# A change to a kernel

A Trainium2 kernel in Tile for eight cores. Each change is traced through the code before it is run; then its result is given, and at the end why.

## The inputs

From the reference program:

~~~python
D_MODEL = 2048
BATCH = 1
SEQ = 512
DEPTH = 1
N_META = 16
CONV_K = 4
GDN_HEADS = 8
GDN_DK = 128
GDN_DV = 128
GDN_CHUNK = 64
GLA_HEADS = 4
GLA_DK = 128
GLA_DV = 256
GLA_CHUNK = 16
GLA_GATE_RANK = 16
GLA_GATE_NORMALIZER = 16.0
GDN_QK = GDN_HEADS * GDN_DK
GDN_V = GDN_HEADS * GDN_DV
GLA_QK = GLA_HEADS * GLA_DK
GLA_V = GLA_HEADS * GLA_DV
MIX_WIDTH = GDN_V + GLA_V
D_FF = -(-8 * D_MODEL // (3 * 256)) * 256
IN_SPLITS = (2 * GDN_QK + GDN_V, GDN_V, GDN_HEADS, GDN_HEADS, GLA_QK, GLA_QK, GLA_V, GLA_V, GLA_GATE_RANK)
D_IN = sum(IN_SPLITS)
IN_OFFSETS = tuple(int(i) for i in np.cumsum(IN_SPLITS)[:-1])
NORM_EPS = 1e-6
kernel_name = "hybrid_gdn_gla_meta_block"
_first_inputs = setup_float32
_narrow_inputs = setup_float32
~~~

The reference program's inputs, by name, type and shape, before any split over the cores:

~~~text
x: bfloat16 [1, 512, 2048]
meta_tokens: bfloat16 [16, 2048]
attn_norm_w: bfloat16 [1, 2048]
w_in: bfloat16 [1, 2048, 7200]
gdn_conv_w: bfloat16 [1, 4, 3072]
gdn_a_log: bfloat16 [1, 8]
gdn_dt_bias: bfloat16 [1, 8]
gdn_norm_w: bfloat16 [1, 128]
gla_gate_w2: bfloat16 [1, 16, 512]
gla_gate_b: bfloat16 [1, 512]
gla_norm_w: bfloat16 [1, 256]
w_out: bfloat16 [1, 2048, 2048]
ffn_norm_w: bfloat16 [1, 2048]
w_gate: bfloat16 [1, 2048, 5632]
w_up: bfloat16 [1, 2048, 5632]
w_down: bfloat16 [1, 5632, 2048]
final_norm_w: bfloat16 [2048]
~~~

## The kernel

This version passes the check below. Parts that the changes do not touch are left out, as marked.

~~~python
from concourse import mybir
import concourse.bass as bass
F32, BF, U16 = mybir.dt.float32, mybir.dt.bfloat16, mybir.dt.uint16
ALU = mybir.AluOpType
AF = mybir.ActivationFunctionType
ALL = ("core_a", "core_b", "hbm")
QUAD = ("core_a", "core_b")
GROUPS = [list(range(8))]
def input_shard_spec():
    return {
        "gdn_a_log": (None, ALL),
        "gdn_dt_bias": (None, ALL),
        "gla_gate_w2": (None, None, QUAD),
        "gla_gate_b": (None, QUAD),
        "ffn_norm_w": (None, ALL),
        "final_norm_w": (ALL,),
        "w_out": (None, None, ALL),
        "w_gate": (None, None, ALL),
        "w_up": (None, None, ALL),
        "w_down": (None, None, ALL),
    }
def kernel(tc, ins, outs):
    nc = tc.nc
    V, A, P, T = nc.vector, nc.scalar, nc.gpsimd, nc.tensor
    EPS = 1e-6
# ... lines 26 to 28 left out
    HALF = [(0, 272), (272, 256)]
    CH = [[0, 1, 2], [3, 4]]
    import contextlib
    es = contextlib.ExitStack()
    with es:
# ... lines 34 to 39 left out
        def sb(shape, dt, name, tag=None):
            return cst.tile(shape, dt, name=name, tag=tag or name)
        TWO = set("gX osq vn0 vn1 Tm0 TTm0 Tm1 TTm1".split())
        CM = set("xr sc se ss ft1 ft2".split())
        ALIAS = {"ot1": "gkd", "l2ln": "gab", "gs1": "gab", "silu01": "silu00", "silu11": "silu10", "gE2": "gng", "l2sq": "ss", "l2ex": "ss"}
# ... lines 45 to 48 left out
        def tmp(shape, dt, tag, bufs=None):
            tg = ALIAS.get(tag, tag)
            if tg in CM:
                return cm.tile(shape, dt, name=tag, tag=tg, bufs=2)
            return wk.tile(shape, dt, name=tag, tag=tg, bufs=bufs or (2 if tg in TWO else 1))
        def pt(shape, tag, dt=F32):
            return ps.tile(shape, dt, name=tag, tag=tag, bufs=2)
        def pj(shape, dt=F32):
            return pt(shape, "pj", dt)
        def pl(shape, dt=F32):
            return pt(shape, "pl", dt)
        act = A.activation
        def rsqrt(dst, src, scale, ln, post=None):
            act(ln, src, AF.Ln, scale=scale, bias=eps_t[0 : src.shape[0]])
            if post is None:
                act(dst, ln, AF.Exp, scale=-0.5)
            else:
                act(dst, ln, AF.Exp, scale=-0.5, bias=post)
        def sigmoid(x, n):
            c = tmp([128, n], BF, "sc")
            V.tensor_scalar_max(c[:], x, -40.0)
            e = tmp([128, n], F32, "se")
            act(e[:], c[:], AF.Exp, scale=-1.0)
            act(e[:], e[:], AF.Ln, bias=1.0)
            s = tmp([128, n], BF, "ss")
            act(s[:], e[:], AF.Exp, scale=-1.0)
            return s
        x_all = sb([128, 16 * 640], BF, "x_all", "xs")
        x_sb = [x_all[:, 2048 * t : 2048 * t + 2048] for t in range(4)]
        xm = sb([128, 2048], BF, "xm", "w_gr")
# ... lines 79 to 86 left out
        S = nc.sync
        S.dma_start(out=rowsA[:], in_=ins["attn_norm_w"][0].rearrange("(k p) -> k p", p=128))
        S.dma_start(out=x_sb[0][:], in_=xin[:, 0])
        for i in range(3):
            A.dma_start(out=rows[4 * i : 4 + 4 * i], in_=ins["gdn_conv_w"][0, :, bass.ds(pid * 128 + 1024 * i, 128)])
        S.dma_start(out=xm[112:128], in_=ins["meta_tokens"][:, :])
        S.dma_start(out=x_sb[1][:], in_=xin[:, 1])
        A.dma_start(out=rows[12:13], in_=ins["gdn_norm_w"][:, :])
        A.dma_start(out=rows[13:15], in_=ins["gla_norm_w"][0].rearrange("(k p) -> k p", p=128))
        A.dma_start(out=rows[15:17], in_=ins["ffn_norm_w"][0].rearrange("(k p) -> k p", p=128))
        A.preload_act_table_set("natural_log_exp_and_others")
        def load_w(name, off, width=128):
            t = sb([128, 16, width], BF, name)
            S.dma_start(out=t[:], in_=w_in[:, :, off])
            return t
        w_k = load_w("w_k", bass.ds(pid * 128 + 1024, 128))
        S.dma_start(out=w_s[:, :, 0:16], in_=w_in[:, :, 7184:7200])
        S.dma_start(out=w_s[:, :, 16:32], in_=w_in[:, :, 4096:4112])
        S.dma_start(out=sc2[:, 0:1], in_=ins["gdn_a_log"][0:1, 0:1].broadcast_to([128, 1]))
        S.dma_start(out=sc2[:, 1:2], in_=ins["gdn_dt_bias"][0:1, 0:1].broadcast_to([128, 1]))
        S.dma_start(out=x_sb[2][:], in_=xin[:, 2])
        S.dma_start(out=x_sb[3][:], in_=xin[:, 3])
        w_q = load_w("w_q", bass.ds(pid * 128, 128))
        w_v = load_w("w_v", bass.ds(pid * 128 + 2048, 128))
        S.dma_start(out=w2[0:16], in_=ins["gla_gate_w2"][0])
        S.dma_start(out=w2[16:17], in_=ins["gla_gate_b"][:, :])
# ... lines 113 to 115 left out
        w_z = load_w("w_z", bass.ds(pid * 128 + 3072, 128))
        w_gr = load_w("w_gr", bass.ds(lh * 256 + 6160, 256), 256)
        x_own = sb([128, 4, 256], BF, "x_own")
        S.dma_start(out=x_own[:], in_=xin[:, :, bass.ds(pid * 256, 256)])
        fw = sb([128, 256], BF, "fw")
        S.dma_start(out=fw[:], in_=ins["final_norm_w"][:].unsqueeze(0).broadcast_to([128, 256]))
        w_o = sb([128, 16, 256], BF, "w_o")
        S.dma_start(out=w_o[:], in_=ins["w_out"][0].rearrange("(k p) c -> p k c", p=128))
# ... lines 124 to 127 left out
        def load_gate_up():
            t = sb([128, 16, 640], BF, "w_u", "xs")
            for k in range(4):
                S.dma_start(out=w_g[k][:], in_=gsrc[:, 4 * k : 4 * k + 4, 0:640])
                S.dma_start(out=t[:, 4 * k : 4 * k + 4], in_=usrc[:, 4 * k : 4 * k + 4, 0:640])
            return t
        def load_wgu():
            t = sb([128, 16, 2, 64], BF, "w_gu", "junk")
            S.dma_start(out=t[:, :, 0], in_=gsrc[:, :, 640:704])
            S.dma_start(out=t[:, :, 1], in_=usrc[:, :, 640:704])
            return t
        def load_wd(after):
            src = ins["w_down"][0].rearrange("(r q) c -> q r c", r=8)
            for k in range(6):
                t = sb([128, 8, 256], BF, f"w_d{k}", ("w_q", "w_k", "w_v", "w_z", "w_gk", "w_gq")[k])
                kp = 128 if k < 5 else 64
                if k == 5:
                    V.memset(t[64:128], 0.0)
                ld = S.dma_start(out=t[0:kp], in_=src[128 * k : 128 * k + kp])
                tc.add_manual_dep(ld.ins, after.name, mybir.DependencyInfo(mybir.DependencyClass.Sync, mybir.DependencyReason.DATA), reason="keep the exchange's DMA path free")
                w_d.append(t)
        ones_b = sb([128, 128], BF, "ones_b")
        V.memset(ones_b[:], 1.0)
        ident = sb([128, 128], BF, "ident")
        def sel(out, in_, op, base, cm, pattern):
            P.affine_select(out=out, in_=in_, pattern=pattern, compare_op=op, fill=0.0, base=base, channel_multiplier=cm)
        sel(ident[:], ones_b[:], ALU.is_equal, 0, 1, [[-1, 128]])
        U_b = sb([128, 128], BF, "U_b")
        SL_b = sb([128, 128], BF, "SL_b")
        SU_b = sb([128, 128], BF, "SU_b")
        Mc = sb([128, 9, 128], BF, "Mc")
        vmask = sb([128, 3], F32, "vmask")
        LEV = (64, 32, 16, 8, 4, 2, 1)
        bd = {1: ident, 128: ones_b}
        ML, MU = {}, {}
        def late_consts():
            sel(U_b[:], ones_b[:], ALU.is_ge, 0, -1, [[1, 128]])
            sel(SL_b[:], ones_b[:], ALU.is_gt, 0, 1, [[-1, 128]])
            P.tensor_sub(SU_b[:], U_b[:], ident[:])
            for s_ in (2, 4, 8, 16, 32, 64):
                t = sb([128, 128], BF, f"bd{s_}")
                v = t[:].rearrange("p (b s) -> p b s", s=s_)
                o = ones_b[:].rearrange("p (b s) -> p b s", s=s_)
                nb = 128 // s_
                sel(v, o, ALU.is_ge, 0, 1, [[-s_, nb], [0, s_]])
                sel(v, v, ALU.is_ge, s_ - 1, -1, [[s_, nb], [0, s_]])
                bd[s_] = t
            for h in (1, 2, 4, 8, 16, 32, 64):
                d = sb([128, 128], BF, f"dd{h}", "ddt" if h < 8 else None)
                P.tensor_sub(d[:], bd[2 * h][:], bd[h][:])
                u = sb([128, 128], BF, f"mu{h}")
# ... lines 179 to 181 left out
            for l, h in enumerate(LEV):
                mv = Mc[:, l].rearrange("p (b t h) -> p b t h", t=2, h=h)
                sl = SL_b[:].rearrange("p (b t h) -> p b t h", t=2, h=h)
                ub = U_b[:].rearrange("p (b t h) -> p b t h", t=2, h=h)
                bh = bd[h][:].rearrange("p (b t h) -> p b t h", t=2, h=h)
                for t, src in ((0, sl), (1, ub)):
                    P.tensor_mul(mv[:, :, t], src[:, :, t], bh[:, :, t])
            P.tensor_copy(Mc[:, 7], U_b[:])
            P.tensor_copy(Mc[:, 8], SL_b[:])
            P.memset(vmask[:], 1.0)
            sel(vmask[:, 0:1], vmask[:, 0:1], ALU.is_gt, 16, -1, [[0, 1]])
        eps_t = sb([128, 1], F32, "eps_t")
        V.memset(eps_t[:], EPS)
        lq_t = sb([128, 1], F32, "lq_t")
        import math
        V.memset(lq_t[:], -0.5 * math.log(128.0))
        wz = sb([128, 512], BF, "wz", "raw0")
        V.memset(wz[:], 0.0)
        pw_ = ps.tile([128, 512], F32, name="warm", tag="g1", bufs=2)
        for _ in range(12):
            T.matmul(pw_[:], lhsT=wz[:, 0:128], rhs=wz[:], start=True, stop=True)
        pr = pl([128, 16], BF)
        T.transpose(pr[:], rowsA[:], ident[0:16, 0:16])
        vecA = sb([128, 16], F32, "vecA")
        V.tensor_copy(vecA[:], pr[:])
        vec = sb([128, 17], F32, "vec")
        diag = sb([128, 12, 128], BF, "diag")
        def row_consts():
            pr = pl([128, 17], BF)
            T.transpose(pr[:], rows[:], ident[0:17, 0:17])
            V.tensor_copy(vec[:], pr[:])
            for i in (4, 5, 6, 7, 0, 1, 2, 3, 8, 9, 10, 11):
                if i < 4:
                    act(diag[:, i], ident[:], AF.Copy, scale=vec[:, i : i + 1])
                else:
                    V.tensor_scalar_mul(diag[:, i], ident[:], vec[:, i : i + 1])
        nea = sb([128, 1], F32, "nea")
        dtb = sb([128, 1], F32, "dtb")
        ssq = sb([128, 5], F32, "ssq")
        rst = sb([128, 5], F32, "rst")
        rst0 = sb([16, 1], F32, "rst0")
        rb = sb([128, 528], F32, "rb")
        V.memset(ssq[:], 1.0)
        def stats(t):
            src = xm if t == 0 else x_sb[t - 1]
            n = 128
            if t != 1:
                junk = sb([128, 2048], BF, "junk")
                act(junk[0:n], src[:], AF.Square, accum_out=ssq[0:n, t : t + 1])
            else:
                junk = sb([128, 2048], BF, f"junkv{t}", "G2_1" if t < 3 else "xm")
                V.scalar_tensor_tensor(out=junk[0:n], in0=src[:], scalar=1.0, in1=src[:], op0=ALU.mult, op1=ALU.mult, accum_out=ssq[0:n, t : t + 1])
        xT = sb([128, 16, 528], BF, "xT")
        lns = sb([128, 8], F32, "lns")
        def hilo(src, nm):
            n = src.shape[1]
            t = cst.tile([128, 2, n], BF, name=nm, tag=nm)
            V.tensor_copy(t[:, 0], src)
            V.tensor_sub(t[:, 1], src, t[:, 0])
            return t
        def bcast_cols(dst, src, sels, ptile, nm):
            hl = hilo(src, nm)
            p = ptile([128, sum(x.shape[1] for x in sels)])
            o = 0
            for c, x in enumerate(sels):
                n = x.shape[1]
                for t in range(2):
                    T.matmul(p[:, o : o + n], lhsT=hl[:, t, c : c + 1].broadcast_to([128, 128]), rhs=x, start=(t == 0), stop=(t == 1))
                o += n
            A.copy(dst, p[:])
            return hl
        def prep(h):
            c0, n = HALF[h]
            for kt in range(16):
                p = (pl if h or kt % 2 else pj)([128, 384], BF)
                blocks = [xm, x_sb[0], x_sb[1]] if h == 0 else [x_sb[2], x_sb[3]]
                for t, b in enumerate(blocks):
                    T.transpose(p[:, 128 * t : 128 * t + 128], b[:, kt * 128 : kt * 128 + 128], ident[:])
                o = 112 if h == 0 else 0
                if kt % 2:
                    act(xT[:, kt, c0 : c0 + n], p[:, o : o + n], AF.Copy, scale=vecA[:, kt : kt + 1])
                else:
                    V.tensor_scalar_mul(xT[:, kt, c0 : c0 + n], p[:, o : o + n], vecA[:, kt : kt + 1])
            cs = CH[h]
            for t in cs:
# ... lines 267 to 269 left out
            if h == 0:
                hl = bcast_cols(rb[:, 0:272], rst[:, 0:3], [ident[:, 112:128], ident[:], ident[:]], pl, "rhl0")
                p = pl([16, 1])
                for t in range(2):
                    T.matmul(p[:], lhsT=ident[:, 112:128], rhs=hl[:, t, 0:1], start=(t == 0), stop=(t == 1))
                V.tensor_copy(rst0[:], p[:])
            else:
                bcast_cols(rb[:, 272:528], rst[:, 3:5], [ident[:], ident[:]], pl, "rhl1")
        raw = [sb([128, 531], BF, f"raw{i}") for i in range(3)]
        for r_ in raw:
            V.memset(r_[:, 0:3], 0.0)
        gq = sb([128, 272], BF, "gq")
        gk = sb([128, 272], BF, "gk")
        zs = sb([128, 512], BF, "zs")
        rs_ = sb([128, 2, 256], BF, "rs_")
        sT = sb([128, 5, 32], F32, "sT")
# ... lines 286 to 295 left out
        MAINC = [(16, 256), (272, 256)]
        def proj(w, c0, n):
            p = pj([128, n])
            for kt in range(16):
                T.matmul(p[:], lhsT=w[:, kt], rhs=xT[:, kt, c0 : c0 + n], start=(kt == 0), stop=(kt == 15))
            return p
        def padded(t, h):
            if h == 0:
                return [((0, 16), t[:, 0:16]), ((16, 272), t[:, 128:384])]
            return [((0, 256), t[:, 384:640])]
        def proj_small(h):
            chs = CH[h]
            p = pj([128, len(chs), 32])
            for i, c in enumerate(chs):
                m, cs = (16, 0) if c == 0 else (128, 16 + 128 * (c - 1))
                for kt in range(16):
                    T.matmul(p[0:m, i], lhsT=xT[:, kt, cs : cs + m], rhs=w_s[:, kt], start=(kt == 0), stop=(kt == 15))
            o = 1 - h
            if h == 0:
                V.tensor_scalar_mul(sT[0:16, 0], p[0:16, 0], rst0[:])
            c = chs[o]
            V.tensor_mul(sT[:, c : c + 2], p[:, o : o + 2], rst[:, c : c + 2].unsqueeze(2).broadcast_to([128, 2, 32]))
        def low_rank():
            V.tensor_copy(lrs[:, 0], sT[:, 0, 0:16])
            V.tensor_copy(lrs[:, 1:3], sT[:, bass.ds(1 + 2 * hf, 2), 0:16])
            p = pl([16, 3, 128], BF)
            for c in range(3):
                T.transpose(p[:, c], lrs[:, c], ident[:])
            V.tensor_copy(lrT[0:16], p[:].rearrange("p a b -> p (a b)"))
        silu = {}
        def proj_conv(i, h):
            c0, n = HALF[h]
            w = (w_q, w_k, w_v)[i]
            p = proj(w, c0, n)
            V.tensor_mul(raw[i][:, 3 + c0 : 3 + c0 + n], p[:], rb[:, c0 : c0 + n])
            yield
            pc = pt([128, n], "pl" if h and i != 1 else "g1")
            for k in range(4):
                T.matmul(pc[:], lhsT=diag[:, 4 * i + k], rhs=raw[i][:, c0 + k : c0 + k + n], start=(k == 0), stop=(k == 3))
            sg = sigmoid(pc[:], n)
            if i == 2:
                for (a, b), dst in padded(vT, h):
                    V.tensor_mul(dst, sg[:, a:b], pc[:, a:b])
            else:
                s = tmp([128, n], BF, f"silu{i}{h}")
                V.tensor_mul(s[:], sg[:], pc[:])
                silu[i, h] = s
        def l2norm(i, h):
            c0, n = HALF[h]
            dstt = (qT, kT)[i]
            s = silu[i, h]
            sq = tmp([128, n], BF, "l2sq")
            V.tensor_mul(sq[:], s[:], s[:])
            pn = pt([128, n], "pl" if h and i != 1 else "g1")
            T.matmul(pn[:], lhsT=ones_b[:], rhs=sq[:], start=True, stop=True)
            ln = tmp([128, n], F32, "l2ln")
            ex = tmp([128, n], BF, "l2ex")
            rsqrt(ex[:], pn[:], 1.0, ln[:], lq_t[:] if i == 0 else None)
            for (a, b), dst in padded(dstt, h):
                V.tensor_mul(dst, s[:, a:b], ex[:, a:b])
        rbG = sb([128, 272], F32, "rbG")
        rstG = sb([128, 2], F32, "rstG")
        def own_tokens():
            t = sb([128, 16, 272], BF, "xG", "G2_1")
            for a in range(4):
                V.tensor_copy(t[:, 4 * a : 4 * a + 4, 16:272], xT[:, 4 * a : 4 * a + 4, bass.ds(hf * 256 + 16, 256)])
            V.tensor_copy(t[:, :, 0:16], xT[:, :, 0:16])
            V.tensor_copy(rbG[:, 0:16], rb[:, 0:16])
            V.tensor_copy(rbG[:, 16:272], rb[:, bass.ds(hf * 256 + 16, 256)])
            V.tensor_copy(rstG[:], rst[:, bass.ds(hf * 2 + 1, 2)])
            return t
        def projG(w, c0):
            p = pj([128, 272 - c0])
            for kt in range(16):
                T.matmul(p[:], lhsT=w(kt), rhs=xG[:, kt, c0:272], start=(kt == 0), stop=(kt == 15))
            return p
        def proj_gk():
            p = projG(lambda kt: w_gk[:, kt], 0)
            V.tensor_mul(gk[:], p[:], rbG[:])
        def proj_gq():
            p = projG(lambda kt: w_gq[:, kt], 16)
            V.scalar_tensor_tensor(out=gq[:, 16:272], in0=p[:], scalar=128.0**-0.5, in1=rbG[:, 16:272], op0=ALU.mult, op1=ALU.mult)
        vmT = sb([128, 2, 16], BF, "vmT")
        def proj_gv():
            p = pj([128, 2, 16])
            for d in range(2):
                for kt in range(16):
                    T.matmul(p[:, d], lhsT=w_gv[:, kt, 128 * d : 128 * d + 128], rhs=xG[:, kt, 0:16], start=(kt == 0), stop=(kt == 15))
            V.tensor_mul(vmT[:], p[:], rbG[:, 0:16].unsqueeze(1).broadcast_to([128, 2, 16]))
            p = pl([16, 2, 128], BF)
            for d in range(2):
                T.transpose(p[:, d], vmT[:, d], ident[:])
            A.copy(v_gla[0:16, 0], p[:].rearrange("p a b -> p (a b)"))
            for c in (1, 2):
                m = 128
                cs = 16 + 128 * (c - 1)
                p = pj([m, 256])
                for kt in range(16):
                    T.matmul(p[:], lhsT=xG[:, kt, cs : cs + m], rhs=w_gv[:, kt], start=(kt == 0), stop=(kt == 15))
                act(v_gla[0:m, c], p[:], AF.Copy, scale=rstG[:, c - 1 : c])
        def gate(p, rbs, dst, col, after=None):
            x = tmp([128, 256], BF, "xr")
            V.tensor_mul(x[:], p[:], rbs)
            sg = sigmoid(x[:], 256)
            with tc.issue_after(after) if after else contextlib.nullcontext():
                V.scalar_tensor_tensor(out=dst, in0=sg[:], scalar=vec[:, col : col + 1], in1=x[:], op0=ALU.mult, op1=ALU.mult)
        def proj_z(h, after=None):
            m0, mn = MAINC[h]
            gate(proj(w_z, m0, mn), rb[:, m0 : m0 + mn], zs[:, 256 * h : 256 * h + 256], 12, after)
        def proj_gr(d, after=None):
            if True:
                gate(projG(lambda kt: w_gr[:, kt, 128 * d : 128 * d + 128], 16), rbG[:, 16:272], rs_[:, d], 13 + d, after)
        S_f = sb([128, 128], F32, "S_f")
        S_b = sb([128, 128], BF, "S_b")
        V.memset(S_f[:], 0.0)
        V.memset(S_b[:], 0.0)
        SG_f = sb([128, 256], F32, "SG_f")
        SG_m = sb([128, 256], F32, "SG_m")
        SG_b = sb([128, 2, 256], BF, "SG_b")
        SG_x = sb([128, 256], BF, "SG_x")
        flags = sb([128, 4, 2], F32, "flags")
        V.memset(flags[:, :, 0:1], 0.0)
        V.memset(flags[:, :, 1:2], 1.0)
        hfv = sb([128, 2], F32, "hfv")
        V.tensor_copy(hfv[:, 0:1], flags[:, 0, bass.ds(hf, 1)])
        V.tensor_copy(hfv[:, 1:2], flags[:, 0, bass.ds(1 - hf, 1)])
        mx = [sb([128, 256], BF, f"mx{h}") for h in range(2)]
        mxg = sb([128, 2, 256], BF, "mxg")
        def c3(t, n):
            return t.unsqueeze(1).broadcast_to([128, n, 128])
        st = [None, None]
        def gdn_intra(h):
            def at(shape, dt=F32):
                return pt(shape, f"g{h}", dt)
            def tm(shape, dt, tag):
                return tmp(shape, dt, tag + str(h))
            chs = CH[h]
            n = len(chs)
            main = [i for i, c in enumerate(chs) if c > 0]
            sm = tm([128, 8, n], F32, "sm")
            y, m_, sp, g, beta, nbeta = (sm[:, j] for j in range(6))
            vm = vmask[:, 0:n] if h == 0 else vmask[:, 1:3]
            ab = tm([128, n, 2], F32, "absel")
            V.tensor_copy(ab[:, :, 0:1], sT[:, chs[0] : chs[0] + n, bass.ds(pid + 16, 1)])
            V.tensor_copy(ab[:, :, 1:2], sT[:, chs[0] : chs[0] + n, bass.ds(pid + 24, 1)])
            V.tensor_scalar_add(y, ab[:, :, 0], dtb[:])
            V.scalar_tensor_tensor(out=m_, in0=y, scalar=-1.0, in1=y, op0=ALU.mult, op1=ALU.min)
            act(sp, m_, AF.Exp)
            act(sp, sp, AF.Ln, bias=1.0)
            V.scalar_tensor_tensor(out=sp, in0=y, scalar=0.0, in1=sp, op0=ALU.max, op1=ALU.add)
            V.scalar_tensor_tensor(out=g, in0=sp, scalar=nea[:], in1=vm, op0=ALU.mult, op1=ALU.mult)
            act(beta, ab[:, :, 1], AF.Exp, scale=-1.0)
            V.tensor_scalar_add(beta, beta, 1.0)
            V.reciprocal(beta, beta)
            V.tensor_mul(beta, beta, vm)
            V.tensor_scalar_mul(nbeta, beta, -1.0)
            ghl = tm([128, 2, n], BF, "ghl")
            glo = tm([128, n], F32, "glo")
# ... lines 454 to 461 left out
            def gsum(out, lhsT):
                for t in range(2):
                    T.matmul(out.rearrange("p a b -> p (a b)"), lhsT=lhsT, rhs=Gu[:, t].rearrange("p a b -> p (a b)"), start=(t == 0), stop=(t == 1))
# ... lines 465 to 468 left out
            D, DT = tm([128, n, 128], BF, "D"), tm([128, n, 128], BF, "DT")
# ... lines 470 to 473 left out
            pc = at([128, 3, n])
            for j, m in enumerate((U_b, SL_b, ones_b)):
                for t in range(2):
                    T.matmul(pc[:, j], lhsT=m[:], rhs=ghl[:, t], start=(t == 0), stop=(t == 1))
# ... lines 478 to 481 left out
            pg = pl([128, n, 128])
            gsum(pg[:], ones_b[:])
            eg = tm([128, n, 128], BF, "eg")
            act(eg[:], pg[:], AF.Exp)
            qkv_t = {}
            def qkv():
# ... lines 488 to 491 left out
                for i, c in enumerate(chs):
                    T.transpose(pk[:, i], kT[:, 128 * c : 128 * c + 128], ident[:])
                kbg, kd, vb = (tm([128, n, 128], BF, nm) for nm in ("kbg", "kd", "vb"))
                for i in range(n):
# ... lines 496 to 498 left out
                for i, c in enumerate(chs):
                    T.transpose(pv[:, i], vT[:, 128 * c : 128 * c + 128], ident[:])
                for i in range(n):
                    act(vb[:, i], pv[:, i], AF.Copy, scale=beta[:, i : i + 1])
                pqk = pl([128, n, 128])
                for i, c in enumerate(chs):
                    T.matmul(pqk[:, i], lhsT=kT[:, 128 * c : 128 * c + 128], rhs=qT[:, 128 * c : 128 * c + 128], start=True, stop=True)
                QKT = tm([128, n, 128], BF, "QKT")
                V.tensor_mul(QKT[:], pqk[:], DT[:])
                qkv_t.update(qd=qd, kbg=kbg, kd=kd, vb=vb, QKT=QKT)
            if h:
                yield
            pkk = at([128, n, 128])
            for i, c in enumerate(chs):
                kc = kT[:, 128 * c : 128 * c + 128]
                T.matmul(pkk[:, i], lhsT=kc, rhs=kc, start=True, stop=True)
            N = tm([128, n, 128], BF, "N")
            for i in range(n):
                V.scalar_tensor_tensor(out=N[:, i], in0=pkk[:, i], scalar=nbeta[:, i : i + 1], in1=D[:, i], op0=ALU.mult, op1=ALU.mult)
            pnt = at([128, n, 128], BF)
            for i in range(n):
                T.transpose(pnt[:, i], N[:, i], ident[:])
            NT = tm([128, n, 128], BF, "NT")
            A.copy(NT[:], pnt[:])
            B8 = c3(bd[8][:], n)
            P1, P1T = (tm([128, n, 128], BF, nm) for nm in ("P1", "P1T"))
            V.tensor_mul(P1[:], N[:], B8)
            V.tensor_mul(P1T[:], NT[:], B8)
            def mm2(pairs):
                p = at([128, n, 128])
                for i in range(n):
                    for j, (l, r) in enumerate(pairs):
                        T.matmul(p[:, i], lhsT=ident[:] if l is ident else l[:, i], rhs=ident[:] if r is ident else r[:, i], start=(j == 0), stop=(j == len(pairs) - 1))
                return p
            def step_pow(Pm, PmT, nm):
                a, b = mm2([(PmT, Pm)]), mm2([(Pm, PmT)])
                Q, QT = tm([128, n, 128], BF, nm), tm([128, n, 128], BF, nm + "T")
                A.copy(Q[:], a[:])
                V.tensor_copy(QT[:], b[:])
                return Q, QT
            def step_x(X, XT, Pm, PmT, nm):
                a, b = mm2([(ident, X), (PmT, X)]), mm2([(Pm, XT)])
                Q, QT = tm([128, n, 128], BF, nm), tm([128, n, 128], BF, nm + "T")
                A.copy(Q[:], a[:])
                V.tensor_add(QT[:], b[:], XT[:])
                return Q, QT
            if h:
                yield
            else:
                qkv()
            P2, P2T = step_pow(P1, P1T, "P2")
            a, b = mm2([(ident, ident), (ident, P1), (ident, P2), (P1T, P2)]), mm2([(ident, ident), (ident, P1T), (ident, P2T), (P1, P2T)])
            X2, X2T = tm([128, n, 128], BF, "X2"), tm([128, n, 128], BF, "X2T")
            A.copy(X2[:], a[:])
            V.tensor_copy(X2T[:], b[:])
            P4, P4T = step_pow(P2, P2T, "P4")
            Tm, TT = step_x(X2, X2T, P4, P4T, "X")
            for s_ in (8, 16, 32, 64):
                if s_ == 8 and h:
                    yield
                    qkv()
                py = mm2([(NT, Tm)])
                Y = tm([128, n, 128], BF, "Y")
                V.tensor_mul(Y[:], py[:], c3(ML[s_][:], n))
                b, T0 = mm2([(Y, TT)]), TT
                if s_ < 64:
                    a = mm2([(ident, Tm), (TT, Y)])
                    Tm = tm([128, n, 128], BF, "Tm")
                    A.copy(Tm[:], a[:])
                TT = tm([128, n, 128], BF, "TTm")
# ... lines 569 to 574 left out
        def gdn_scan(h):
            def at(shape, dt=F32):
                return pt(shape, f"g{h}", dt)
# ... lines 578 to 581 left out
            for i, c in enumerate(chs):
                pu = at([128, 128])
                T.matmul(pu[:], lhsT=TT[:, i], rhs=vb[:, i], start=True, stop=False)
                T.matmul(pu[:], lhsT=nw[:, i], rhs=S_b[:], start=False, stop=True)
                vn = tmp([128, 128], BF, f"vn{h}")
                A.copy(vn[:], pu[:])
                if c > 0:
                    T.matmul(po[:, 128 * mi : 128 * mi + 128], lhsT=S_b[:], rhs=qd[:, i], start=True, stop=False)
                    T.matmul(po[:, 128 * mi : 128 * mi + 128], lhsT=vn[:], rhs=QKT[:, i], start=False, stop=True)
                    mi += 1
                if c == 4:
                    break
                pS = at([128, 128])
                T.matmul(pS[:], lhsT=kd[:, i], rhs=vn[:], start=True, stop=True)
                V.scalar_tensor_tensor(out=S_b[:], in0=S_f[:], scalar=ec[:, 2, i : i + 1], in1=pS[:], op0=ALU.mult, op1=ALU.add)
                V.scalar_tensor_tensor(out=S_f[:], in0=S_f[:], scalar=ec[:, 2, i : i + 1], in1=pS[:], op0=ALU.mult, op1=ALU.add)
            st[h] = (po, at)
        def gdn_out(h):
            po, at = st[h]
            o_norm([po[:]], 128.0, [zs[:, 256 * h : 256 * h + 256]], [mx[h][:]], at)
        def o_norm(parts, width, gate, dst, at):
            pn = at([128, 256])
            for j, p in enumerate(parts):
                sq = tmp([128, 256], BF, "osq")
                act(sq[:], p, AF.Square)
                T.matmul(pn[:], lhsT=ones_b[:], rhs=sq[:], start=(j == 0), stop=(j == len(parts) - 1))
            ts = []
            for p, g in zip(parts, gate):
                t = tmp([128, 256], BF, f"ot{len(ts)}")
                V.tensor_mul(t[:], p, g)
                ts.append(t)
            ln = tmp([128, 256], F32, "oln")
            rr = tmp([128, 256], BF, "orr")
# ... lines 615 to 619 left out
        def gla():
# ... lines 621 to 635 left out
            def expo(l0, nl):
                p = at([128, nl, 2, 128])
                for i, c in enumerate(mains):
                    T.matmul(p[:, :, i], lhsT=la_t[:, c], rhs=Mc[:, l0 : l0 + nl], start=True, stop=True)
                return p
# ... lines 641 to 646 left out
            for l0 in (0, 2, 4, 6):
                nl = min(2, 7 - l0)
                pe = expo(l0, nl)
                X = tmp([128, 2, 2, 128], BF, "gX", 4)
# ... lines 651 to 660 left out
        def gla_state():
# ... lines 662 to 665 left out
            E = tmp([128, 16], F32, "Em")
# ... lines 667 to 684 left out
        def gla_scores():
# ... lines 686 to 696 left out
            def keep(l0, p):
                for j in range(min(2, 7 - l0)):
                    V.copy_predicated(sc[:], MU[LEV[l0 + j]][:].bitcast(U16).unsqueeze(1).broadcast_to([128, 2, 128]), p[:, j])
            for l0 in (0, 2, 4, 6):
                nl = min(2, 7 - l0)
                X = Xs[l0 // 2]
# ... lines 703 to 705 left out
                    def vv(t):
                        return t.rearrange("p c (b t h) -> p (c b) t h", t=2, h=hh)
# ... lines 708 to 719 left out
        def gla_out():
# ... lines 721 to 730 left out
            for i in range(2):
                for d in range(2):
                    o = pod[:, d, 128 * i : 128 * i + 128]
                    T.matmul(o, lhsT=SG_b[:, i, 128 * d : 128 * d + 128], rhs=qg[:, i], start=True, stop=False)
                    T.matmul(o, lhsT=v_gla[:, 1 + i, 128 * d : 128 * d + 128], rhs=sc[:, i], start=False, stop=True)
            o_norm([pod[:, 0], pod[:, 1]], 256.0, [rs_[:, 0], rs_[:, 1]], [mxg[:, 0], mxg[:, 1]], at)
        def exchange(dst, src, stream, **kw):
            with tc.collective(replica_groups=GROUPS, shared_outs=[dst], sems=1, stream=stream) as cc:
                (recv,) = cc.sems
                inc = cc.remote_dma_broadcast_einops(dst, src, remote_sem=recv, **kw)
                send = next(i for i in reversed(nc.cur_bb.bb.instructions) if i.engine == mybir.EngineType.Pool)
                cc.wait_inc(recv, inc, acquire=[dst])
            return send
        def allgather(dst, src, stream):
            return exchange(dst, src, stream, repeat="R p f -> S p R f")
        def alltoall(dst, src, stream):
            exchange(dst, src, stream, rearrange="R p S f -> S p R f")
        def own_x():
            for j in range(2):
                p = pl([128, 512], BF)
                for t in range(4):
                    T.transpose(p[:, 128 * t : 128 * t + 128], x_own[:, t, 128 * j : 128 * j + 128], ident[:])
                V.tensor_copy(xoT[:, j], p[:])
        def split2(dst, n, s):
            m = s.shape[1]
            V.tensor_copy(dst[:, n : n + m], s)
            V.tensor_sub(dst[:, n + m : n + 2 * m], s, dst[:, n : n + m])
        def outproj(h):
            hft = sb([128, 2, 256], F32, f"hft{h}", "hft")
            sqs = []
            tag = "pj" if h else "g0"
            pp = [pt([128, 256], tag) for _ in range(2)]
            for j in range(2):
                for r in range(8):
                    last = T.matmul(pp[j][:], lhsT=w_o[:, r, 128 * j : 128 * j + 128], rhs=G1d[:, h, r], start=(r == 0), stop=False)
                yield last.ins
            for j in range(2):
                p = pp[j]
                for r in range(4):
                    for d in range(2):
                        last = T.matmul(p[:], lhsT=w_o[:, 8 + 2 * r + d, 128 * j : 128 * j + 128], rhs=G1g[:, 2 * r + h, d], start=False, stop=(r == 3 and d == 1))
                hf_ = hft[:, j]
                V.tensor_add(hf_, p[:], xoT[:, j, 256 * h : 256 * h + 256])
                sq = tmp([128, 256], BF, "xr")[:]
                act(sq, hf_, AF.Square)
                sqs.append(sq)
                V.tensor_scalar_mul(pay[h][:, 256 * j : 256 * j + 256], hf_, vec[:, 15 + j : 16 + j])
                A.copy(hb[h][:, j], hf_)
            pq = pt([128, 2], tag)
            for i in range(2):
                for j in range(2):
                    T.matmul(pq[:, i : i + 1], lhsT=sqs[j][:, 128 * i : 128 * i + 128], rhs=ones_b[:, 0:1], start=(j == 0), stop=(j == 1))
            split2(pay[h], 512, pq[:])
            yield last.ins
        def ffn_norm(h):
            s, r, ln = (sb([128, 2], F32, f"{nm}{h}") for nm in ("fss", "frs", "fln"))
            first = V.tensor_reduce(out=s[:], in_=G2[h][:, :, 512:516].rearrange("p r (a c) -> p c r a", a=2), axis=mybir.AxisListType.XY, op=ALU.add)
            rsqrt(r[:], s[:], 1.0 / 2048, ln[:])
            bcast_cols(rb2[h], r[:], [ident[:], ident[:]], pj, f"fhl{h}")
            return first.ins
        def gateup(h):
            g = G2[h]
            def pf(shape):
                return pt(shape, ("g0", "g1")[h])
            def mm(p, w):
                last = None
                for kt in range(16):
                    i = T.matmul(p, lhsT=w(kt), rhs=g[:, kt // 2, 256 * (kt % 2) : 256 * (kt % 2) + 256], start=(kt == 0), stop=(kt == 15))
                    last = i if kt == 3 else last
                return last.ins
            V.memset(actt[h][64:128, 0], 0.0)
            for j, ct in enumerate((5, 0, 1, 2, 3, 4)):
                t1, t2 = tmp([128, 256], BF, "ft1"), tmp([128, 256], BF, "ft2")
                pg_ = pf([128, 256])
                if ct < 5:
                    last = mm(pg_[:], lambda kt: w_g[kt // 4][:, kt % 4, 128 * ct : 128 * ct + 128])
                    V.tensor_mul(t1[:], pg_[:], rb2[h])
                    yield last
                    pu_ = pf([128, 256])
                    mm(pu_[:], lambda kt: w_u[:, kt, 128 * ct : 128 * ct + 128])
                    s1 = sigmoid(t1[:], 256)
                    V.tensor_mul(s1[:], s1[:], t1[:])
                    V.tensor_mul(t2[:], pu_[:], rb2[h])
                    V.tensor_mul(actt[h][:, j], s1[:], t2[:])
                else:
                    last = mm(pg_[:], lambda kt: w_gu[:, kt].rearrange("p a c -> p (a c)"))
                    V.tensor_mul(t1[:], pg_[:], rb2[h])
                    s1 = sigmoid(t1[:], 256)
                    V.tensor_mul(s1[0:64], s1[0:64], t1[0:64])
                    V.tensor_mul(actt[h][0:64, j], s1[0:64], t1[64:128])
                yield last
        def send_act(h, a):
            return allgather(GA[h][a][:].rearrange("p r j n -> p r (j n)"), actt[h][:, 3 * a : 3 * a + 3].rearrange("p j n -> p (j n)"), f"act{h}{a}")
        def down(c):
            h, i = c // 2, c % 2
            p = pt([128, 256], "pj")
            for j, k in enumerate((5, 0, 1, 2, 3, 4)):
                for r in range(8):
                    T.matmul(p[:], lhsT=GA[h][j // 3][:, r, j % 3, 128 * i : 128 * i + 128], rhs=w_d[k][:, r], start=(j == 0 and r == 0), stop=(j == 5 and r == 7))
                if j == 0:
                    for q in range(2):
                        T.matmul(p[:, 128 * q : 128 * q + 128], lhsT=hb[h][:, q, 128 * i : 128 * i + 128], rhs=ident[:], start=False, stop=False)
            ss, s, r, ln = (sb([128, 1], F32, f"{nm}{c}") for nm in ("zss", "zs2", "zr2", "zln"))
            jk = sb([128, 256], BF, f"zjk{c}", "zs")
            act(jk[:], p[:], AF.Square, accum_out=ss[:])
            V.tensor_mul(pay2[c][:, 0:256], p[:], fw[:])
            split2(pay2[c], 256, ss[:])
            allgather(G3[c], pay2[c][:], f"fin{c}")
            V.tensor_reduce(out=s[:], in_=G3[c][:, :, 256:258], axis=mybir.AxisListType.XY, op=ALU.add)
            rsqrt(r[:], s[:], 1.0 / 2048, ln[:])
            o = zo[h][:, i]
            V.tensor_scalar_mul(o, G3[c][:, :, 0:256], r[:])
            S.dma_start(out=outs[0][0, 128 * c : 128 * c + 128], in_=o.rearrange("p r f -> p (r f)"))
        def run(g):
            for _ in g:
                pass
        prep(0)
        row_consts()
        run(proj_conv(1, 0))
        late_consts()
        proj_small(0)
        V.tensor_copy(dtb[:], sc2[:, 1:2])
        act(nea[:], sc2[:, 0:1], AF.Exp)
        V.tensor_scalar_mul(nea[:], nea[:], -1.0)
        l2norm(1, 0)
        run(proj_conv(0, 0))
        run(proj_conv(2, 0))
        l2norm(0, 0)
        prep(1)
        for _ in gdn_intra(0):
# ... lines 861 to 870 left out
        gla_state()
        intra1 = gdn_intra(1)
        next(intra1)
        scores = gla_scores()
        next(scores)
        proj_gr(0)
        glo = gla_out()
        first = next(glo)
        with tc.issue_after(first):
            for _ in scores:
                pass
        proj_gr(1, first)
        proj_z(0, first)
        with tc.issue_after(first):
            gdn_out(0)
        G1d = sb([128, 2, 8, 256], BF, "G1d", "G2_1")
        allgather(G1d[:, 0], mx[0][:], "g1a")
        for _ in glo:
            pass
        G1g = sb([128, 8, 2, 256], BF, "G1g", "w_gv")
        sent = allgather(G1g[:].rearrange("p r a b -> p r (a b)"), mxg[:].rearrange("p a b -> p (a b)"), "g1g")
        tc.hold_ready_signals(GROUPS, sent, stream="g2a")
        w_u = load_gate_up()
        w_gu = load_wgu()
        xoT = sb([128, 2, 512], BF, "xoT", "w_gr")
        own_x()
        with tc.issue_after(first):
            run(proj_conv(1, 1))
            l2norm(1, 1)
            convs = [proj_conv(i, 1) for i in (0, 2)]
            for g in convs:
                next(g)
        proj_z(1)
        out0 = outproj(0)
        last = next(out0)
        with tc.issue_after(last):
            next(intra1)
        next(out0)
        pay = [sb([128, 516], BF, "pay0", "raw1")]
        hb = [sb([128, 2, 256], BF, "hb0", "rs_")]
        rb2a = sb([128, 2, 256], F32, "rb2a", "x_own")
        rb2 = [rb2a[:, 0], rb2a[:, 1]]
        last = next(out0)
        with tc.issue_after(last):
            next(intra1)
            for g in convs:
                run(g)
        G2 = [sb([128, 8, 516], BF, "G2_0", "xT")[:]]
        allgather(G2[0], pay[0][:], "g2a")
        load_wd(ffn_norm(0))
        actt = [sb([128, 6, 256], BF, f"act{h}", ("diag", "v_gla")[h]) for h in range(2)]
        gu0 = gateup(0)
        last = next(gu0)
        with tc.issue_after(last):
            l2norm(0, 1)
            for _ in intra1:
                pass
            gdn_scan(1)
            gdn_out(1)
        allgather(G1d[:, 1], mx[1][:], "g1b")
        hb.append(sb([128, 2, 256], BF, "hb1", "qT"))
        pay.append(sb([128, 516], BF, "pay1", "raw0"))
        out1 = outproj(1)
        next(out1)
        next(out1)
        last = next(out1)
        G2.append(sb([128, 8, 516], BF, "G2_1", "G2_1")[:])
        allgather(G2[1], pay[1][:], "g2b")
        wks.close()
        lt = es.enter_context(tc.sbuf_pool(name="lt", bufs=1))
        GA = [[lt.tile([128, 8, 3, 256], BF, name=f"GA0{a}", tag=f"GA0{a}") for a in range(2)], []]
        for a in range(2):
            for j in range(4 if a == 0 else 6):
                with tc.issue_after(last) if (a, j) >= (1, 3) else contextlib.nullcontext():
                    next(gu0)
            send_act(0, a)
        ffn_norm(1)
        pay2 = [sb([128, 258], BF, f"py2{c}", ("kT", "vT", "gq", "gk")[c]) for c in range(4)]
        G3 = [sb([128, 8, 258], BF, f"G3_{c}", ("w_o", "w_gr")[c])[:] for c in range(2)]
        zo = [sb([128, 2, 8, 256], BF, "zout0", "w_gv")]
        gu1 = gateup(1)
        next(gu1)
        with tc.issue_after(next(gu1)):
            down(0)
            down(1)
        GA[1] = [sb([128, 8, 3, 256], BF, f"GA1{a}", ("xT", "xs")[a]) for a in range(2)]
        for a in range(2):
            for _ in range(3 if a == 0 else 6):
                next(gu1)
            send_act(1, a)
        G3 += [sb([128, 8, 258], BF, f"G3_{c}", f"w_g{c}")[:] for c in range(2, 4)]
        zo.append(sb([128, 2, 8, 256], BF, "zout1", "G2_1"))
        down(2)
        down(3)
~~~

## The check

Each version is built for the chip and then run in the instruction-level simulator with its race detector on. The run must end, and the outputs must be finite and agree with the reference within bounds. A version can fail by a data race, a semaphore race, a deadlock, NaN or inf, wrong values, a read of memory that it has not written, or a refusal by the build. The simulator fills memory that was never written with NaN and refuses most reads of bytes that still belong to an earlier tile. Tile gives a tile its slot at its first write; tiles of one tag take their slots in the order in which the code first writes them, while other ready work may be reordered; a deadlock over slots is found when the kernel is built. The race detector takes semaphore waits and drains, with what follows from them, as order. Queue order serves between TensorE's matmuls and transposes, except in the row-tile case below; on another engine it does not order a compute instruction's write after an earlier compute instruction's read, whatever the distance. It also counts as data races, when nothing orders them, two engines on one PSUM bank and 32-partition quadrant, reads included; two matmuls from different row tiles of one tiling mode into one bank and quadrant; and two Pool instructions in which different Q7 cores both read or both write the same 16 partitions, the cores being counted from each operand's start partition. A wait on an engine's compute instruction covers its earlier compute instructions. Most reads of SBUF or PSUM bytes last written under another tensor's name are refused, padding included.

## Change 1, to the kernel above

~~~diff
--- before.py
+++ after.py
@@ -198,7 +198,7 @@
         wz = sb([128, 512], BF, "wz", "raw0")
         V.memset(wz[:], 0.0)
         pw_ = ps.tile([128, 512], F32, name="warm", tag="g1", bufs=2)
-        for _ in range(12):
+        for _ in range(9):
             T.matmul(pw_[:], lhsT=wz[:, 0:128], rhs=wz[:], start=True, stop=True)
         pr = pl([128, 16], BF)
         T.transpose(pr[:], rowsA[:], ident[0:16, 0:16])
@@ -225,11 +225,11 @@
         def stats(t):
             src = xm if t == 0 else x_sb[t - 1]
             n = 128
-            if t != 1:
+            if t not in (1, 4):
                 junk = sb([128, 2048], BF, "junk")
                 act(junk[0:n], src[:], AF.Square, accum_out=ssq[0:n, t : t + 1])
             else:
-                junk = sb([128, 2048], BF, f"junkv{t}", "G2_1" if t < 3 else "xm")
+                junk = sb([128, 2048], BF, f"junkv{t}", "G2_1")
                 V.scalar_tensor_tensor(out=junk[0:n], in0=src[:], scalar=1.0, in1=src[:], op0=ALU.mult, op1=ALU.mult, accum_out=ssq[0:n, t : t + 1])
         xT = sb([128, 16, 528], BF, "xT")
         lns = sb([128, 8], F32, "lns")
@@ -399,6 +399,11 @@
             sg = sigmoid(x[:], 256)
             with tc.issue_after(after) if after else contextlib.nullcontext():
                 V.scalar_tensor_tensor(out=dst, in0=sg[:], scalar=vec[:, col : col + 1], in1=x[:], op0=ALU.mult, op1=ALU.mult)
+        def proj_z1():
+            m0, mn = MAINC[1]
+            p = proj(w_z, m0, mn)
+            yield
+            gate(p, rb[:, m0 : m0 + mn], zs[:, 256:512], 12)
         def proj_z(h, after=None):
             m0, mn = MAINC[h]
             gate(proj(w_z, m0, mn), rb[:, m0 : m0 + mn], zs[:, 256 * h : 256 * h + 256], 12, after)
@@ -424,6 +429,12 @@
         def c3(t, n):
             return t.unsqueeze(1).broadcast_to([128, n, 128])
         st = [None, None]
+        hook = {}
+        def keep_warm(n):
+            p = pj([128, 256])
+            with tc.issue_after(hook[1].ins):
+                for _ in range(n):
+                    T.matmul(p[:], lhsT=ones_b[:], rhs=Mc[:, 0:2], start=True, stop=True)
         def gdn_intra(h):
             def at(shape, dt=F32):
                 return pt(shape, f"g{h}", dt)
@@ -514,7 +525,9 @@
                 T.matmul(pkk[:, i], lhsT=kc, rhs=kc, start=True, stop=True)
             N = tm([128, n, 128], BF, "N")
             for i in range(n):
-                V.scalar_tensor_tensor(out=N[:, i], in0=pkk[:, i], scalar=nbeta[:, i : i + 1], in1=D[:, i], op0=ALU.mult, op1=ALU.mult)
+                last = V.scalar_tensor_tensor(out=N[:, i], in0=pkk[:, i], scalar=nbeta[:, i : i + 1], in1=D[:, i], op0=ALU.mult, op1=ALU.mult)
+            if h:
+                yield last.ins
             pnt = at([128, n, 128], BF)
             for i in range(n):
                 T.transpose(pnt[:, i], N[:, i], ident[:])
@@ -528,19 +541,23 @@
                 p = at([128, n, 128])
                 for i in range(n):
                     for j, (l, r) in enumerate(pairs):
-                        T.matmul(p[:, i], lhsT=ident[:] if l is ident else l[:, i], rhs=ident[:] if r is ident else r[:, i], start=(j == 0), stop=(j == len(pairs) - 1))
+                        hook[h] = T.matmul(p[:, i], lhsT=ident[:] if l is ident else l[:, i], rhs=ident[:] if r is ident else r[:, i], start=(j == 0), stop=(j == len(pairs) - 1))
                 return p
             def step_pow(Pm, PmT, nm):
                 a, b = mm2([(PmT, Pm)]), mm2([(Pm, PmT)])
                 Q, QT = tm([128, n, 128], BF, nm), tm([128, n, 128], BF, nm + "T")
                 A.copy(Q[:], a[:])
                 V.tensor_copy(QT[:], b[:])
+                if h:
+                    keep_warm(3)
                 return Q, QT
             def step_x(X, XT, Pm, PmT, nm):
                 a, b = mm2([(ident, X), (PmT, X)]), mm2([(Pm, XT)])
                 Q, QT = tm([128, n, 128], BF, nm), tm([128, n, 128], BF, nm + "T")
                 A.copy(Q[:], a[:])
                 V.tensor_add(QT[:], b[:], XT[:])
+                if h:
+                    keep_warm(8)
                 return Q, QT
             if h:
                 yield
@@ -551,6 +568,8 @@
             X2, X2T = tm([128, n, 128], BF, "X2"), tm([128, n, 128], BF, "X2T")
             A.copy(X2[:], a[:])
             V.tensor_copy(X2T[:], b[:])
+            if h:
+                keep_warm(3)
             P4, P4T = step_pow(P2, P2T, "P4")
             Tm, TT = step_x(X2, X2T, P4, P4T, "X")
             for s_ in (8, 16, 32, 64):
@@ -786,18 +805,19 @@
             s, r, ln = (sb([128, 2], F32, f"{nm}{h}") for nm in ("fss", "frs", "fln"))
             first = V.tensor_reduce(out=s[:], in_=G2[h][:, :, 512:516].rearrange("p r (a c) -> p c r a", a=2), axis=mybir.AxisListType.XY, op=ALU.add)
             rsqrt(r[:], s[:], 1.0 / 2048, ln[:])
+            yield first.ins
             bcast_cols(rb2[h], r[:], [ident[:], ident[:]], pj, f"fhl{h}")
-            return first.ins
         def gateup(h):
             g = G2[h]
             def pf(shape):
                 return pt(shape, ("g0", "g1")[h])
             def mm(p, w):
-                last = None
+                ret = []
                 for kt in range(16):
                     i = T.matmul(p, lhsT=w(kt), rhs=g[:, kt // 2, 256 * (kt % 2) : 256 * (kt % 2) + 256], start=(kt == 0), stop=(kt == 15))
-                    last = i if kt == 3 else last
-                return last.ins
+                    if kt in (3, 15):
+                        ret.append(i.ins)
+                return ret
             V.memset(actt[h][64:128, 0], 0.0)
             for j, ct in enumerate((5, 0, 1, 2, 3, 4)):
                 t1, t2 = tmp([128, 256], BF, "ft1"), tmp([128, 256], BF, "ft2")
@@ -839,8 +859,10 @@
             V.tensor_reduce(out=s[:], in_=G3[c][:, :, 256:258], axis=mybir.AxisListType.XY, op=ALU.add)
             rsqrt(r[:], s[:], 1.0 / 2048, ln[:])
             o = zo[h][:, i]
-            V.tensor_scalar_mul(o, G3[c][:, :, 0:256], r[:])
-            S.dma_start(out=outs[0][0, 128 * c : 128 * c + 128], in_=o.rearrange("p r f -> p (r f)"))
+            dst = outs[0][0, 128 * c : 128 * c + 128].rearrange("p (r f) -> p r f", r=8)
+            for a, q in ((0, S), (4, A)):
+                V.tensor_scalar_mul(o[:, a : a + 4], G3[c][:, a : a + 4, 0:256], r[:])
+                q.dma_start(out=dst[:, a : a + 4], in_=o[:, a : a + 4])
         def run(g):
             for _ in g:
                 pass
@@ -900,12 +922,17 @@
             convs = [proj_conv(i, 1) for i in (0, 2)]
             for g in convs:
                 next(g)
-        proj_z(1)
+        z1 = proj_z1()
+        next(z1)
         out0 = outproj(0)
         last = next(out0)
         with tc.issue_after(last):
+            first = next(intra1)
+        with tc.issue_after(first):
+            run(z1)
+        last = next(out0)
+        with tc.issue_after(last):
             next(intra1)
-        next(out0)
         pay = [sb([128, 516], BF, "pay0", "raw1")]
         hb = [sb([128, 2, 256], BF, "hb0", "rs_")]
         rb2a = sb([128, 2, 256], F32, "rb2a", "x_own")
@@ -917,10 +944,13 @@
                 run(g)
         G2 = [sb([128, 8, 516], BF, "G2_0", "xT")[:]]
         allgather(G2[0], pay[0][:], "g2a")
-        load_wd(ffn_norm(0))
+        fn0 = ffn_norm(0)
+        load_wd(next(fn0))
         actt = [sb([128, 6, 256], BF, f"act{h}", ("diag", "v_gla")[h]) for h in range(2)]
         gu0 = gateup(0)
-        last = next(gu0)
+        last, full = next(gu0)
+        with tc.issue_after(full):
+            run(fn0)
         with tc.issue_after(last):
             l2norm(0, 1)
             for _ in intra1:
@@ -944,13 +974,15 @@
                 with tc.issue_after(last) if (a, j) >= (1, 3) else contextlib.nullcontext():
                     next(gu0)
             send_act(0, a)
-        ffn_norm(1)
+        fn1 = ffn_norm(1)
+        next(fn1)
         pay2 = [sb([128, 258], BF, f"py2{c}", ("kT", "vT", "gq", "gk")[c]) for c in range(4)]
         G3 = [sb([128, 8, 258], BF, f"G3_{c}", ("w_o", "w_gr")[c])[:] for c in range(2)]
         zo = [sb([128, 2, 8, 256], BF, "zout0", "w_gv")]
         gu1 = gateup(1)
-        next(gu1)
-        with tc.issue_after(next(gu1)):
+        with tc.issue_after(next(gu1)[1]):
+            run(fn1)
+        with tc.issue_after(next(gu1)[1]):
             down(0)
             down(1)
         GA[1] = [sb([128, 8, 3, 256], BF, f"GA1{a}", ("xT", "xs")[a]) for a in range(2)]
~~~

### Trace

1. The hunks in order.
- Warm-up loop 12 to 9: writes to `pw_` (tag g1).
- `stats`: t = 4 moves from ScalarE to VectorE, scratch `junkv4` in tag G2_1, `ssq[:, 4:5]`.
- New `proj_z1`: a pj bank held over a `yield`, then `gate` into `zs[:, 256:512]`.
- New `hook` and `keep_warm`: a pj tile written by dummy matmuls.
- `gdn_intra`: one more `yield` for h = 1 after N; `hook[h]` set in `mm2`; `keep_warm` calls in `step_pow`, in `step_x` and after X2.
- `ffn_norm` becomes a generator that stops before `bcast_cols(rb2[h], ...)`; `mm` returns two instructions.
- `down`: the last scaling and the store are split in halves over S and A.
- Main sequence: `z1`, a rearranged `intra1`/`out0`, `fn0` and `fn1` run in two parts round `gateup`.

2. Warm-up. Each of the 9 trips has `start=True, stop=True` and writes the same [128, 512] fp32 bank. Nothing printed reads `pw_`; `wz` is written by `V.memset(wz[:], 0.0)` first. Fewer trips change no value.

3. `stats(4)`. Does the new tenant of G2_1 come too late? `junkv4` is 2048 bf16 = 4096 bytes, under the later `xG` (16·272·2 = 8704 bytes), so the tag does not grow. Its result is column 4 of `ssq`, which `rst[:, 3:5]` in `prep(1)` needs; `xG` copies `xT` columns up to 527, which `prep(1)` writes. The calls of `stats` and of `own_tokens` are among the left-out lines, so their exact order is not claimed. Operands are two SBUF inputs from partition 0 and an fp32 accumulator column, the form t = 1 had already.

4. `intra1` resumptions. Are the yields still matched to the calls? For h = 1 they are: before `pkk` (1), after N with `last.ins` (2), before P2 (3), at `s_ == 8` (4). The callers: `next(intra1)` after `gla_state()` stops at 1; `first = next(intra1)` stops at 2 and receives an instruction; `next(intra1)` under the second `out0` yield stops at 3; the one under the third stops at 4; `for _ in intra1` finishes. `out0` also has three yields, and its third part, which uses `pay[0]`, runs after `pay = [...]`. The counts agree.

5. `keep_warm`. `hook[1]` is set by `mm2` before any call, because every call follows `mm2` with h = 1. `p` is [128, 256] fp32, 1 KiB, one bank; `ones_b` is written by `V.memset(ones_b[:], 1.0)` and `Mc[:, 0:2]` in `late_consts`, the printed loop over LEV filling indices 0 and 1. The output is 2-D and the moving operand is [128, 2, 128], both 256 columns; elsewhere the shapes are made equal, so acceptance by the builder is a small uncertainty. Each dummy matmul is a complete group in its own bank, and the tile is released without a reader, so no other group is disturbed.

6. `proj_z1`. p holds one of two pj slots while `outproj(0)` uses tag g0 and the intra part uses g1; `run(z1)` reads it before later pj users. `rb` columns 272..527 come from `prep(1)`. Nothing waits on a later pj tile, so no slot cycle appears.

7. `ffn_norm` against `gateup`, h = 0. Who writes `rb2[0]` before its first read? `rb2a = sb([128, 2, 256], F32, "rb2a", "x_own")` only declares it. Its only writer is `A.copy(dst, p[:])` inside `bcast_cols(rb2[h], ...)`. `load_wd(next(fn0))` runs the reduce and the rsqrt and stops at `yield first.ins`, ahead of that call. Then `last, full = next(gu0)` runs `gateup` to its first yield.

8. First trip by hand: j = 0, ct = 5, so the else branch. `mm(pg_[:], ...)` issues 16 matmuls, then `V.tensor_mul(t1[:], pg_[:], rb2[h])`, then the sigmoid, both multiplications into `actt[0][0:64, 0]`, and only then `yield last`. No yield stands between the matmuls and the read. So the VectorE read of `rb2[0]` is recorded before `run(fn0)` is reached.

9. Could the scheduler put the copy first all the same? Dependencies follow the order in which the code records accesses. The later `A.copy` into `rb2[0]` is a write after the earlier read, so it must wait for that read; `tc.issue_after(full)` only adds TensorE order to `fn0`'s matmuls. Nothing reverses the pair. The slot is also taken at the first write, which comes after the read; the 2048 bytes of tag x_own carry `x_own` (4·256·2 = 2048 bytes). The multiplication has no value written under the name `rb2a` to read.

10. h = 1 repeats it. `next(fn1)` stops before the broadcast, `next(gu1)[1]` runs the ct = 5 trip with its read of `rb2[1]`, and `run(fn1)` writes afterwards. Middle trips (ct 0 to 4) come after the broadcast and would be served.

11. `mm` and callers. `kt in (3, 15)` gives a two-item list, which `last, full = ...` and `[1]` take apart correctly; other callers drop it.

12. `down`. Each half of `o` is [128, 4, 256] and `dst[:, a : a + 4]` has the same shape; a = 0 and 4 cover all 8 blocks. The Trainium skill's DMA page lists ScalarE and SyncE as issuers of plain hardware-generated DMAs, so the A queue is legal. Both stores read after their own multiplication, tracked by Tile.

13. Weighing. The certain fault is the read of `rb2[0]` in the first `gateup` trip before `bcast_cols` has written it, on every schedule; the h = 1 copy is met later. The small doubt over operand shape in `keep_warm` ranks below it, as does the chance that the builder itself rejects a tile read without a write. The forecast is a read of never-written or another tile's memory.

Verdict before the run: it reads memory that it has not written, or goes out of bounds (chance of passing: 3 in 100).

### Result

The version read memory that it had not written, or went out of bounds.

~~~text
concourse.bass_interp.WorkerFailure: Worker process crashed during simulation: 1 (exit code 1), 2 (exit code 1), 3 (exit code 1), 4 (exit code 1), 5 (exit code 1), 6 (exit code 1), 7 (exit code 1), 8 (exit code 1)
Worker 1 raised RuntimeError: Attempt to read data for sbuf tensor rb2a_1602 (id: 237) accessed memory that's potentially conflicting with
- x_own_156 (line 41, id: 21)
(The other workers' errors are in this exception's `raised`, and on stderr.)
~~~

## Trying a fix

Steps 7 to 10 already found it. `rb2a_1602` is the tile whose half `rb2[0]` the first `gateup` trip reads; the conflicting `x_own_156` is the earlier tenant of its tag. A yield between the ct = 5 matmuls and that read, for both halves, restores the order.

~~~diff
--- before.py
+++ after.py
@@ -835,4 +835,5 @@
                 else:
                     last = mm(pg_[:], lambda kt: w_gu[:, kt].rearrange("p a c -> p (a c)"))
+                    yield last
                     V.tensor_mul(t1[:], pg_[:], rb2[h])
                     s1 = sigmoid(t1[:], 256)
@@ -952,4 +953,5 @@
         with tc.issue_after(full):
             run(fn0)
+        next(gu0)
         with tc.issue_after(last):
             l2norm(0, 1)
@@ -983,4 +985,5 @@
         with tc.issue_after(next(gu1)[1]):
             run(fn1)
+        next(gu1)
         with tc.issue_after(next(gu1)[1]):
             down(0)
~~~

Each broadcast is now recorded between the ct = 5 matmuls and their first use of `rb2[h]`. Every `gateup` gains one yield and one `next`, twelve in all, so the later counts and both sends keep their places. The broadcast takes a pj bank while `pg_` holds one of two g0 or g1 banks, which closes no cycle. A second fault in the split stores or the dummy matmuls, hidden so far, is the remaining risk, and a modest one. Chance of passing: 88 in 100.

The patched version passed the check.

The pass confirms that each broadcast now precedes its first use, and that the twelve `next` calls per generator leave both sends in place; the patched version was not run on a chip. The patch cures the fault for both halves together, so no hunk is proven alone. It gives up no part of the change: the broadcast matmuls still follow the ct = 5 matmuls. The feared second fault did not appear.

## Why change 1 failed

The rule is the check's refusal of bytes that still belong to an earlier tile. It decides here because Tile orders accesses as the code records them, so a write recorded after a read cannot supply it. Before the change `load_wd(ffn_norm(0))` and `ffn_norm(1)` each finished their broadcast before `gateup` began.

The fault would also give wrong results on a chip: the code makes the multiply use old `x_own` bits as fp32 factors, giving wrong gate and up values in the ct = 5 trip (not run).

The trace in hindsight. The forecast was right. Step 8 decided it, by finding no yield between the ct = 5 matmuls and the read of `rb2[h]`; step 9 followed with the record order and the slot. One detail of step 8 is false: of the two multiplications after the sigmoid only the second writes `actt[0][0:64, 0]`, while the first writes `s1[0:64]`; nothing in the argument rests on it. The counts of step 4 hold: four yields in `intra1`, three in `out0`. Step 3 rested partly on left-out calls and said so. The result settles the doubt in step 13: the builder accepted the read and the simulator refused it. It also settles step 5, since the mixed-shape `keep_warm` matmul was built and stands unchanged in the patched version. Step 10's second fault, `rb2[1]`, never got a report; the patched version removes it.

To carry over. When a helper is split into a generator so that its write comes after some of another generator's `next` calls, follow that generator to the last `yield` reached before the write and check that no read that needs the written value lies before it. If a `yield` is added, recount every caller's `next` calls.
